# A change to a kernel

A Trainium2 kernel in raw Bass. Each change is traced through the code before it is run; then its result is given, and at the end why.

## The inputs

From the reference program:

~~~python
D_MODEL = 1024
BATCH = 1
SEQ = 512
DEPTH = 2
D_FF = 2816
MLA_HEADS = 4
MLA_NOPE_DIM = 64
MLA_ROPE_DIM = 32
MLA_V_DIM = 64
MLA_Q_LORA = 256
MLA_KV_LORA = 128
DIFF_HEADS = 4
DIFF_QK_DIM = 32
DIFF_V_DIM = 64
NSA_HEADS = 8
NSA_GROUPS = 2
NSA_DK = 64
NSA_DV = 64
CMP_BLOCK = 32
CMP_STRIDE = 16
CMP_HIDDEN = 256
SEL_BLOCK = 64
SEL_TOPK = 16
WINDOW = 512
NSA_Q_BLOCK = 64
ATTN_Q_BLOCK = 128
ROPE_THETA = 10000.0
EPS = 1e-6
NEG = -1e30
FORCE = 1e4
D_MIX = MLA_HEADS * MLA_V_DIM + DIFF_HEADS * DIFF_V_DIM + NSA_HEADS * NSA_DV
IN_SPLITS = (
    MLA_Q_LORA,
    MLA_KV_LORA,
    MLA_ROPE_DIM,
    DIFF_HEADS * 2 * DIFF_QK_DIM,
    DIFF_HEADS * 2 * DIFF_QK_DIM,
    DIFF_HEADS * DIFF_V_DIM,
    NSA_HEADS * NSA_DK,
    3 * 2 * NSA_GROUPS * NSA_DK,
    NSA_HEADS * 3,
)
N_IN = sum(IN_SPLITS)
DEPTH_2 = 1
GRID_W = 64
CTX_LEN = 256
RET_HEADS = 4
RET_DK = 128
RET_DV = 128
RET_CHUNK = 128
GLA_HEADS = 4
GLA_DK = 64
GLA_DV = 128
GLA_RANK = 16
GLA_TAU = 16.0
def setup_inputs(seed=0):
    out = dict(first_inputs(seed))
    for name, value in second_inputs(seed + 1).items():
        if name != "x":
            out[name + "_2"] = value
    return out
def setup_inputs(seed=0):
    import zlib
    import numpy as np
    out = dict(_drawn_inputs(seed))
    spreads = {}
    factors = {'ffn_norm_g': 3.142,
     'mix_norm_g': 2.919,
     'mla_q_norm_g': 8.0,
     'mla_kv_norm_g': 8.0,
     'diff_norm_g': 5.53,
     'nsa_cmp_pos': 8.0,
     'nsa_cmp_b1': 8.0,
     'nsa_gate_b': 8.0,
     'norm1_w_2': 6.953,
     'norm2_w_2': 2.717,
     'ret_norm_w_2': 8.0,
     'gla_norm_w_2': 7.958,
     'norm3_w_2': 7.591}
    for name, (base, spread) in spreads.items():
        noise = np.random.default_rng([zlib.crc32(name.encode()), seed]).standard_normal(out[name].shape)
        drawn = base * np.exp(spread * noise) if base else spread * noise
        out[name] = jnp.asarray(drawn.astype(out[name].dtype))
    for name, factor in factors.items():
        out[name] = (out[name] * factor).astype(out[name].dtype)
    return out
~~~

## The kernel

This version passes the check below. Parts that the changes do not touch are left out, as marked.

~~~python
from contextlib import ExitStack
import numpy as np
import concourse.bass as bass
from concourse import mybir
F32 = mybir.dt.float32
F32R = mybir.dt.float32r
BF16 = mybir.dt.bfloat16
ALU = mybir.AluOpType
ACT = mybir.ActivationFunctionType
AX_X = mybir.AxisListType.X
P = 128
D = 1024
KD = D // P
T = 512
TT = T // P
# ... lines 16 to 29 left out
NSA_H, NSA_G = 8, 2
DV = 64
CMP_BLOCK, CMP_STRIDE, CMP_HID = 32, 16, 256
NC = (T - CMP_BLOCK) // CMP_STRIDE + 1
# ... lines 34 to 63 left out
UNIT_MAPS = ([[("mla", h, 0), ("mla", h + 1, 0)] for h in (0, 2)]
             + [[("diff", h, m), ("diff", h + 1, m)] for h in (0, 2) for m in range(2)]
             + [[(kind, c, 0), (kind, NSA_H // NSA_G + (c ^ 1), 0)] for c in range(NSA_H // NSA_G) for kind in ("slc", "win")])
UN = len(UNIT_MAPS)
# ... lines 68 to 74 stand in the diff
COND_M = 32
assert len(ADA_AT) == ADA_SLOTS // 2 and max(ADA_AT) + 1 < NU + 5 and ADA_SLOTS % ADA_RING == 0 and ADA_K * COND_M == P
AT_CMP, AT_CMP_EXP, AT_CMP_TURN, AT_FIRST, AT_ROOT, AT_DIFF, AT_LAST = 1, 2, 6, 10, 12, 13, 4
X_LAG, O_LAG = 3, 4
SCORE_ORDER, TURN_ORDER = [], []
for _t in range(NU + X_LAG):
    _i, _s = divmod(_t, UN)
# ... lines 82 to 93 left out
GLA_H, GLA_DK, GLA_RANK, GLA_TAU = 4, 64, 16, 16.0
# ... lines 95 to 97 left out
IN_2 = dict(zip(("rq", "rk", "rv", "rg", "gq", "gk", "gv", "gg", "gates"),
                (int(v) for v in np.cumsum((0, 512, 512, 512, 512, 256, 256, 512, 512 + 2 * GLA_RANK - P)))))
IN_2.update(rk_ctx=IN_2["rk"], gk_ctx=IN_2["gk"])
GATE_ROW = P - 2 * GLA_RANK
SLOTS_2 = []
for _kind, _slots in (("rk", 4), ("rq", 4), ("rk_ctx", 4), ("rv", 4), ("gk", 2), ("gq", 2), ("gk_ctx", 2), ("gv", 4),
                      ("gates", 2), ("rg", 4), ("gg", 4)):
    for _j in range(_slots):
        _wide = {"rk_ctx": (2, 4 * P), "rv": (2, 4 * P), "gv": (2, 4 * P), "gk_ctx": (4, 2 * P), "gates": (4, P)}
# ... lines 107 to 110 left out
for _s, (_kind, _j, _k0, _nk, _n) in enumerate(SLOTS_2):
# ... lines 112 to 117 left out
    else:
        OUTS_2.append((_s, _kind, _j, 0, _tiles % 4))
        _tiles += 1
        if _kind == "gates":
# ... lines 122 to 137 left out
GATE_HALVES = (slice(0, (TT + TCT) // 2), slice((TT + TCT) // 2, TT + TCT))
# ... lines 139 to 142 left out
    def __init__(self, sem, per_layer, start=0):
        self.sem, self.per_layer, self.start = sem, per_layer, start
    def __call__(self, layer, n):
        return self.sem, layer * self.per_layer + (self.start + n)
def build(nc, a, out):
    ctx = ExitStack()
    with ctx:
# ... lines 150 to 165 left out
        h_hi = put("h_hi", [P, KD, T], F32R)
# ... lines 167 to 174 left out
        ones = put("ones", [P, P])
# ... lines 176 to 185 left out
        cmp_any = put("cmp_any", [P, 1])
# ... lines 187 to 224 left out
        q_nsa = put("q_nsa", [P, 4, T])
# ... lines 226 to 237 left out
        gates = put("gates", [P, TT, 3 * NSA_H])
# ... lines 239 to 241 left out
        cmp_mask = put("cmp_mask", [P, TT, NC])
        cmp_hid = put("cmp_hid", [P, 2, 2, 2, NC])
        k_cmp = put("k_cmp", [P, NC])
        neg_max = put("neg_max", [P, MAPS])
        exp_sum = put("exp_sum", [P, MAPS])
        scaled_inv = put("scaled_inv", [P, MAPS])
        cmp_stats = put("cmp_stats", [P, 3, NSA_H])
# ... lines 249 to 296 left out
        def over(name, shape, at, dt=F32):
# ... lines 298 to 324 left out
        psum = ctx.enter_context(nc.psum_tensor("psum", [P, 8, 512], F32))
# ... lines 326 to 388 left out
        probs_t_dve = signal("probs_t_dve", NU)
# ... lines 390 to 392 left out
        ada_read = signal("ada_read", ADA_SLOTS)
        ada_turned = signal("ada_turned", ADA_SLOTS // 2)
        cmp_step = signal("cmp_step", 7 * TT + 2)
# ... lines 396 to 401 left out
        diff_std = signal("diff_std", 2 * TT)
# ... lines 403 to 522 left out
        def _(sp):
            sp.dma_start(ident[:], a["c_ident"]).then_inc(x_rows_loaded, 16)
            sp.dma_start(x_rows[:], a["x"][0].rearrange("(t p) d -> p t d", p=P)).then_inc(x_rows_loaded, 16)
            sp.dma_start(ones[:], a["c_ones"]).then_inc(consts_loaded, 16)
# ... lines 527 to 544 left out
            sp.dma_start(cmp_any[:], a["c_cmp_any"]).then_inc(consts_loaded, 16)
# ... lines 546 to 566 left out
            def mixer(layer):
# ... lines 568 to 571 left out
                def load_params():
                    sp.wait_ge(*x_updated(layer, MIX_Y0))
                    for dst, src in (
                            (cmp_mask[:], a["c_cmp_mask"]),
# ... lines 576 to 664 left out
            for way, name in enumerate(("f", "b")):
                at = slice(way * 2 * P, (way + 1) * 2 * P)
# ... lines 667 to 688 left out
        def _(pool):
            for i in range(SLOTS):
                nc.gpsimd.memset(w_raw[:, i, :], 0.0).then_inc(lo_ready, 1)
            def low(turn):
                for i in range(SLOTS):
                    pool.wait_ge(hi_ready, turn * SLOTS + (i + 1))
                    nc.gpsimd.tensor_tensor(w_lo[:, i, :], w_raw[:, i, :], w_hi[:, i, :].bitcast(F32),
# ... lines 696 to 712 stand in the diff
                        pool.wait_ge(*cmp_step(layer, 2 + 7 * i + 7))
                        pool.wait_ge(*cmp_exp(layer, i + 1))
                        nc.gpsimd.tensor_tensor(cmp_p[:, :, 0:NC], cmp_p[:, :, 0:NC],
                                                cmp_stats[:, 2, :].rearrange("p (h o) -> p h o", o=1).broadcast_to([P, NSA_H, NC]),
# ... lines 717 to 727 left out
        def _(act):
# ... lines 729 to 815 left out
            def mixer_projections(layer):
# ... lines 817 to 827 left out
                def hidden(v):
                    act.wait_ge(*hid_turned(layer, v + 1))
                    for half in range(2):
                        last = nc.scalar.activation(cmp_hid[:, v, half, :, :], psum[:, 6, half * 64:(half + 1) * 64].rearrange("p (g n) -> p g n", g=2)[:, :, 0:NC],
# ... lines 832 to 883 left out
                for s in range(N_T, ROW_S0):
                    if s == ROW_S0 - 1:
                        act.wait_ge(*turn_read(layer, GATE_EVENT))
                        nc.scalar.activation(gates[:], gates[:], ACT.Exp, scale=-1.0).then_inc(gate_exp.sem, 1)
# ... lines 888 to 903 left out
                nc.scalar.activation(k_cmp[:], psum[:, 4, 0:NC], ACT.Copy)
                act.wait_ge(*lam_step(layer, 3))
                for r in range(4):
                    last = nc.scalar.activation(v_cmp[32 * r:32 * r + NC, :, r * DV:(r + 1) * DV],
                                                psum[32 * r:32 * r + NC, 5, 0:2 * DV].rearrange("p (g d) -> p g d", g=2), ACT.Copy)
# ... lines 909 to 917 left out
                    nc.scalar.activation(v_diff[:, t, :], bank[:, 0:2 * P], ACT.Copy)
                    nc.scalar.activation(v_slc[:, t, :], bank[:, 2 * P:3 * P], ACT.Copy)
                    copy(v_win[:, t, :], bank[:, 3 * P:4 * P])
                next_split(PROJ_SLOTS - 1)
# ... lines 922 to 928 stand in the diff
                    u = t - X_LAG
                    if u >= 0:
# ... lines 931 to 948 stand in the diff
                        if step == AT_LAST and i:
                            last_high(i - 1)
                        if step == AT_FIRST:
                            act.wait_ge(*o_done(layer, i * UN + FIRST_NSA))
                            if i:
                                act.wait_ge(*diff_sum(layer, i))
                            nc.scalar.activation(diff_sq[:], psum[:, 6, 2 * P:4 * P], ACT.Square).then_inc(diff_std.sem, 1)
                            nc.scalar.activation(h_hi[:, 0:2, at], psum[:, 6, 0:2 * P].rearrange("p (c q) -> p c q", c=2),
                                                 ACT.Copy).then_inc(o_hi_ready.sem, 1)
                        if step == AT_ROOT:
# ... lines 959 to 961 left out
                            nc.scalar.activation(diff_root[:], psum[:, 6, 0:2 * P], ACT.Sqrt, bias=eps[:, 0:1], scale=1.0 / DV).then_inc(diff_std.sem, 1)
                        if step == AT_DIFF:
                            act.wait_ge(*diff_step(layer, 3 * i + 3))
                            nc.scalar.activation(h_hi[:, 2:4, at], diff_out[:].rearrange("p (c q) -> p c q", c=2), ACT.Copy).then_inc(o_hi_ready.sem, 1)
# ... lines 966 to 974 left out
            rows = [(x_lat, 0, T)]
            for c in range(KD - 1):
                square(0, 0, 0, c, rows)
# ... lines 978 to 983 left out
            with act.Fori(0, DEPTH) as layer:
                xg_high(layer, 0, 0, KD - 1, lambda c: next_gains[:, c:c + 1])
                norm_statistics(layer, 0, 0, rows, KD - 1, 5)
                late_ffn(layer, FFN_S0[0], FFN_N0[0], lambda c: square(layer, 1, MIX_Y0, c, rows))
                norm_statistics(layer, 1, MIX_Y0, rows, KD - 1)
                norm_high(layer, 1, [(h_hi, 0, T)])
# ... lines 990 to 993 left out
                norm_statistics(layer, 2, FFN_Y0[1], rows, KD - 1, 5)
                def next_norm(c):
                    xg_high(layer + 1, 0, 0, c, lambda c: next_gains[:, c:c + 1])
                    square(layer + 1, 0, 0, c, rows)
                late_ffn(layer, FFN_S0[1], FFN_N0[1], next_norm)
            xg_high(LAST, 0, 0, KD - 1, lambda c: next_gains[:, c:c + 1])
            norm_statistics(LAST, 0, 0, rows, KD - 1)
# ... lines 1001 to 1003 left out
            norm_high(LAST, 0, [(h_hi, 0, T), (h_ctx_hi, T, C)], lambda c, g: mod[:, g, c:c + 1])
            ffn(LAST, S_FFN1, 0, BOTH, lambda c: square(LAST, 2, Y_MIX2, c, both))
            norm_statistics(LAST, 2, Y_MIX2, both, KD - 1)
            norm_high(LAST, 1, [(h_hi, 0, T), (h_ctx_hi, T, C)], lambda c, g: mod[:, g, 3 * KD + c:3 * KD + c + 1])
            ropes = plain = 0
            for s in range(len(SLOTS_2)):
                outs = [o for o in OUTS_2 if o[0] == s]
                turn, pos = slot_of(LAST, S_MIX2 + s)
                for i, (_, kind, j, t, b) in enumerate(outs):
                    bank = psum[:, b, :]
                    if i == len(outs) - 1 or kind == "gates":
# ... lines 1015 to 1027 left out
                    elif kind in ("gates", "gates_ctx"):
                        at = slice(0, T) if kind == "gates" else slice(T, TC)
# ... lines 1030 to 1078 left out
            def copy_states(t):
                nonlocal copies
                for way in range(2):
# ... lines 1082 to 1086 left out
                    for r in range(2):
                        rows = slice(GLA_DK * r, GLA_DK * (r + 1))
                        last = nc.scalar.activation(gla_state[rows, way, :, slot, :],
                                                    psum[rows, 6 + way, :].rearrange("p (q r e) -> p q r e", q=PAIRS, r=2)[:, :, r, :], ACT.Copy)
# ... lines 1091 to 1103 left out
            for b in range(4):
                at = slice(b * 512, (b + 1) * 512)
# ... lines 1106 to 1118 left out
            for h in range(2 * RET_H + 2):
# ... lines 1120 to 1137 left out
                if g >= 0:
                    act.wait_ge(merged, g + 1)
                    o = rq[:, g, :] if g < RET_H else rk[:, g - RET_H, :]
                    nc.scalar.activation(h_hi[:, g, :], o, ACT.Copy).then_inc(merge_hi, 1)
# ... lines 1142 to 1157 left out
        def _(dve):
# ... lines 1159 to 1179 left out
            def inverse_root(layer, v, groups, bank=0, done=True):
# ... lines 1181 to 1185 left out
                nc.vector.scalar_tensor_tensor(rstd[:, 0:o + n], squares[:, 0, 0:o + n], 1.5, rstd[:, 0:o + n], ALU.add, ALU.mult).then_inc(rstd_ready.sem, 1)
# ... lines 1187 to 1204 left out
            nc.vector.tensor_reduce(cond_sum[:], ident[:].rearrange("p (k m) -> p m k", m=COND_M)[:, 0:2, :], AX_X, ALU.add).then_inc(cond_ready, 1)
# ... lines 1206 to 1229 left out
            def ffn(layer, s, f, y, groups, gate_scale, then):
                width = groups[-1][0] + groups[-1][2]
                for part, (f0, nf) in enumerate(PARTS):
# ... lines 1233 to 1246 left out
                    for c in range(KD):
                        turn, pos = slot_of(layer, s + c)
                        dve.wait_ge(slot_used, turn * SLOTS + (SLOTS + pos + 1))
                        for g, (o, x, n) in enumerate(groups):
                            acc = psum[:, 6 + c % 2, 0:n] if g == 0 else psum[:, 2 + 3 * (c % 2), 0:n]
                            last = nc.vector.scalar_tensor_tensor(x_lat[:, c, :] if g == 0 else x_ctx[:, c, :], acc,
                                                                  gate_scale(c, g), x_lat[:, c, :] if g == 0 else x_ctx[:, c, :],
                                                                  ALU.mult, ALU.add)
# ... lines 1255 to 1259 left out
            def late_ffn(layer, v, s, f, y, then):
                inverse_root(layer, v, [(0, T)], 5, False)
                for part, (f0, nf) in enumerate(PARTS):
# ... lines 1263 to 1280 left out
                    for c in range(KD):
                        turn, pos = slot_of(layer, s + c)
                        dve.wait_ge(slot_used, turn * SLOTS + (SLOTS + pos + 1))
                        nc.vector.scalar_tensor_tensor(x_lat[:, c, :], psum[:, 6 + c % 2, :], 0.5, x_lat[:, c, :], ALU.mult, ALU.add).then_inc(x_updated.sem, 1)
# ... lines 1285 to 1288 left out
            def mixer_projections(layer):
                events, ropes, aux_v = 0, 0, 0
                def roped_tile(x, rows, dsts):
                    nonlocal events, ropes
                    r0, n, dim = rows
# ... lines 1294 to 1303 left out
                    for dst in dsts:
                        last = nc.vector.tensor_tensor(dst, normed[r0:r0 + n, 0, 0:T], normed[r0:r0 + n, 1, 0:T], ALU.add)
                    last.then_inc(roped.sem, 1)
                    ropes += 1
                def block_taps(v):
# ... lines 1309 to 1313 left out
                    def place(g, odd, x):
                        rows = slice(DV * odd, DV * (odd + 1))
                        for b in range(CMP_BLOCK // CMP_STRIDE):
                            half = CMP_STRIDE // 2
                            pos = pos_cols[rows, v * CMP_BLOCK + b * CMP_STRIDE:v * CMP_BLOCK + (b + 1) * CMP_STRIDE]
                            last = nc.vector.tensor_tensor(
                                taps[rows, g, b * half:(b + 1) * half, 0:NC].rearrange("p j n -> p n j"),
                                x[rows, b * CMP_STRIDE:(b + NC) * CMP_STRIDE].rearrange("p (n j o) -> p n j o", j=half, o=2)[:, :, :, odd],
                                pos.rearrange("p (a j o) -> p a j o", a=1, o=2)[:, :, :, odd].broadcast_to([DV, NC, half]), ALU.add)
# ... lines 1323 to 1329 left out
                nc.vector.memset(taps[:, :, :, NC:CMP_BLOCK], 0.0)
# ... lines 1331 to 1335 left out
                nc.vector.tensor_reduce(lam_stats[:, 0:2], products, AX_X, ALU.add).then_inc(lam_step.sem, 1)
# ... lines 1337 to 1361 left out
                places = {"nq": lambda j: q_nsa[:, j, :], "ks": lambda j: k_slc[:], "kw": lambda j: k_win[:],
# ... lines 1363 to 1373 left out
                nc.vector.tensor_tensor(gates[:], psum[:, 2 + events % 2, :].rearrange("p (t n) -> p t n", t=TT)[:, :, GATE_AT:P],
                                        gate_bias[:].rearrange("p (o n) -> p o n", o=1).broadcast_to([P, TT, 3 * NSA_H]),
                                        ALU.add).then_inc(turn_read.sem, 1)
# ... lines 1377 to 1381 left out
                nc.vector.tensor_scalar(gates[:], gates[:], 1.0, None, ALU.add).then_inc(gate_step.sem, 1)
                dve.wait_ge(*gate_step(layer, 1))
                nc.vector.reciprocal(gates[:], gates[:]).then_inc(gate_step.sem, 1)
            def cmp_softmax(layer, i):
                n = 2 + 7 * i
                scores = cmp_p[:, :, 0:NC]
                def wide(x):
                    return x.rearrange("p (h o) -> p h o", o=1).broadcast_to([P, NSA_H, NC])
                dve.wait_ge(*scores_done(layer, SCORE_AT["cmp", i] + 1))
                if i:
# ... lines 1392 to 1398 stand in the diff
                dve.wait_ge(*cmp_step(layer, n + 2))
                nc.vector.tensor_tensor(scores, scores, wide(cmp_stats[:, 0, :]), ALU.subtract).then_inc(cmp_step.sem, 1)
            def cmp_sums(layer, i):
                n = 2 + 7 * i
                dve.wait_ge(*cmp_exp(layer, i + 1))
                nc.vector.tensor_reduce(cmp_stats[:, 1, :], cmp_p[:, :, 0:NC], AX_X, ALU.add).then_inc(cmp_step.sem, 1)
                dve.wait_ge(*cmp_step(layer, n + 4))
# ... lines 1406 to 1414 stand in the diff
                if i:
                    dve.wait_ge(*o_done(layer, (i - 1) * UN + FIRST_NSA + 7))
# ... lines 1417 to 1423 stand in the diff
                nc.vector.memset(cmp_p[:], 0.0).then_inc(cmp_step.sem, 1)
                dve.wait_ge(*cmp_step(layer, 1))
                nc.vector.memset(cmp_stats[:], 0.0).then_inc(cmp_step.sem, 1)
                dve.wait_ge(*cmp_step(layer, 2))
                for t in range(NU + O_LAG + 1):
                    i, step = divmod(t, UN)
# ... lines 1430 to 1443 stand in the diff
                        dve.wait_ge(*exp_ready(layer, u + 1))
                        cols = slice(2 * u, 2 * u + 2)
                        nc.vector.reciprocal(scaled_inv[:, cols], exp_sum[:, cols]).then_inc(factor_ready.sem, 1)
                    if t - 1 in ADA_AT:
                        n = ADA_AT[t - 1]
                        dve.wait_ge(*ada_turned(layer, n + 1))
                        at = bass.ds(layer * ADA_SLOTS + 2 * n, 2)
# ... lines 1451 to 1457 stand in the diff
                            cmp_softmax(layer, i)
                        if step == AT_CMP_EXP:
                            cmp_sums(layer, i)
                        if step == AT_LAST and i:
                            last_low(i - 1)
                        if step == AT_FIRST:
# ... lines 1464 to 1467 left out
                            nc.vector.tensor_tensor(h_lo[:, 0:2, at], psum[:, 6, 0:2 * P].rearrange("p (c q) -> p c q", c=2),
                                                    h_hi[:, 0:2, at].bitcast(F32), ALU.subtract).then_inc(o_lo_ready.sem, 1)
                        if step == AT_ROOT:
                            dve.wait_ge(*diff_std(layer, 2 * i + 2))
# ... lines 1472 to 1477 left out
                        if step == AT_DIFF:
                            dve.wait_ge(*o_hi_ready(layer, 3 * i + 2))
                            nc.vector.tensor_tensor(h_lo[:, 2:4, at], diff_out[:].rearrange("p (c q) -> p c q", c=2),
                                                    h_hi[:, 2:4, at].bitcast(F32), ALU.subtract).then_inc(o_lo_ready.sem, 1)
# ... lines 1482 to 1488 left out
            def mixer_output(layer):
                for c in range(KD):
                    turn, pos = slot_of(layer, OUT_S0 + c)
                    dve.wait_ge(slot_used, turn * SLOTS + (SLOTS + pos + 1))
                    nc.vector.tensor_tensor(x_lat[:, c, :], psum[:, 6 + c % 2, :], x_lat[:, c, :], ALU.add).then_inc(x_updated.sem, 1)
# ... lines 1494 to 1499 left out
            with dve.Fori(0, DEPTH) as layer:
# ... lines 1501 to 1507 left out
                lats = [(x_lat, 0, T, h_hi, h_lo)]
# ... lines 1509 to 1531 left out
            for n in range(3):
                nc.vector.scalar_tensor_tensor(mod_gain[:, n], mod[:, :, (3 * n + 1) * KD:(3 * n + 2) * KD].rearrange("p g c -> p c g"), 1.0,
                                               gains_2[:, ROW_NORM + n * KD:ROW_NORM + (n + 1) * KD].rearrange("p (c o) -> p c o", o=1).broadcast_to([P, KD, 2]),
                                               ALU.add, ALU.mult)
# ... lines 1536 to 1541 left out
            both = [(x_lat, 0, T, h_hi, h_lo), (x_ctx, T, C, h_ctx_hi, h_ctx_lo)]
# ... lines 1543 to 1547 left out
            for r in range(2 * RET_H):
# ... lines 1549 to 1555 left out
                nc.vector.tensor_tensor(dst[:, r % RET_H, :], normed[:, 0, 0:T], normed[:, 1, 0:T], ALU.add).then_inc(roped_2, 1)
# ... lines 1557 to 1560 left out
            steps = 2
            def next_step(op):
                nonlocal steps
                op.then_inc(log_step, 1)
                steps += 1
                dve.wait_ge(log_step, steps)
            dve.wait_ge(log_step, 2)
            next_step(nc.vector.tensor_scalar(s, u, 2.0, None, ALU.add))
# ... lines 1569 to 1572 left out
            for k in range(15, 1, -2):
                next_step(nc.vector.scalar_tensor_tensor(a0, a0, 1.0 / k, s2, ALU.add, ALU.mult))
            next_step(nc.vector.scalar_tensor_tensor(a0, a0, 1.0, s, ALU.add, ALU.mult))
            next_step(nc.vector.tensor_scalar(a0, a0, -2.0, None, ALU.mult))
            next_step(nc.vector.scalar_tensor_tensor(lg, flat, 0.0, a0, ALU.min, ALU.add))
            dve.wait_ge(block2_loaded, 32)
            nc.vector.tensor_tensor(key_decay[:], key_pos[:].rearrange("p w (t o) -> p w t o", o=1).broadcast_to([P, 2, TCT, RET_H]),
                                    log_decay[:].rearrange("p w (o h) -> p w o h", o=1).broadcast_to([P, 2, TCT, RET_H]), ALU.mult).then_inc(key_step, 1)
# ... lines 1581 to 1583 left out
            for way in range(2):
                for t in range(TCT):
                    last = nc.vector.tensor_tensor(ctx_keys[:, way, t, :].rearrange("p (h d) -> p h d", h=RET_H),
                                                   rk_ctx[:, t, :].rearrange("p (h d) -> p h d", h=RET_H),
                                                   key_decay[:, way, t, :].rearrange("p (h o) -> p h o", o=1).broadcast_to([P, RET_H, RET_DK]), ALU.mult)
            last.then_inc(ctx_keys_ready, 1)
            for half, tiles in enumerate(GATE_HALVES):
                for t in range(tiles.start, tiles.stop):
                    dve.wait_ge(gate_done, t + 1)
                    nc.vector.tensor_tensor(log_gates[:, t, :], psum[:, 6 + t % 2, :], gate_b[:], ALU.add).then_inc(gate_read, 1)
# ... lines 1594 to 1597 left out
            for way in range(2):
                side = distance[:, STRIP + way * P:STRIP + (way + 1) * P].rearrange("p (o n) -> p o n", o=1).broadcast_to([P, RET_H, P])
# ... lines 1600 to 1602 left out
            nc.vector.tensor_tensor(strip[:, :, MID:MID + P], strip_mid[:, 0], strip_mid[:, 1], ALU.add).then_inc(strip_ready, 1)
# ... lines 1604 to 1608 left out
            for h in range(RET_H):
# ... lines 1610 to 1615 left out
                nc.vector.tensor_tensor(q_dec[:], q_dec[:], rq[:, h:h + 1, :].broadcast_to([P, 2, T]), ALU.mult).then_inc(q_dec_ready, 1)
            for t in range(TT + TCT):
# ... lines 1618 to 1621 left out
                nc.vector.tensor_tensor(gk_dec[:, t % 2], gk_dec[:, t % 2], keys.broadcast_to([P, 2, 2 * P]), ALU.mult).then_inc(gk_dec_ready, 1)
# ... lines 1623 to 1643 left out
            def gla_factors(n, c, p):
# ... lines 1645 to 1650 left out
                nc.vector.tensor_tensor(f[:, LEVELS + 1:2 * LEVELS + 1, :], f[:, LEVELS + 1:2 * LEVELS + 1, :],
                                        gk[:, p:p + 1, at].broadcast_to([P, LEVELS, P]), ALU.mult).then_inc(factors_ready, 1)
# ... lines 1653 to 1663 left out
            def centre(h):
                dve.wait_ge(mean_done, h + 1)
                nc.vector.scalar_tensor_tensor(rq[:, h, :], psum[:, h % 2, :], -1.0 / P, rq[:, h, :], ALU.mult, ALU.add).then_inc(centred, 1)
            def merge_low(h):
                dve.wait_ge(merge_hi, h + 1)
                o = rq[:, h, :] if h < RET_H else rk[:, h - RET_H, :]
                nc.vector.tensor_tensor(h_lo[:, h, :], o, h_hi[:, h, :].bitcast(F32), ALU.subtract).then_inc(merge_lo, 1)
# ... lines 1671 to 1679 left out
            for h in range(2 * RET_H):
                o = rq[:, h, :] if h < RET_H else rk[:, h - RET_H, :]
                dve.wait_ge(merge_std, 2 * h + 2)
                nc.vector.scalar_tensor_tensor(gk[:, h % 2, :], psum[:, 2 + h % 2, :], P * EPS, gk[:, h % 2, :], ALU.add, ALU.mult).then_inc(merge_inv, 1)
# ... lines 1684 to 1695 left out
            for c in range(KD):
                turn, pos = slot_of(LAST, S_MIX2 + len(SLOTS_2) + c)
                dve.wait_ge(slot_used, turn * SLOTS + (SLOTS + pos + 1))
                nc.vector.scalar_tensor_tensor(x_lat[:, c, :], psum[:, 6 + c % 2, :], res[:, 1, c, 0:1], x_lat[:, c, :], ALU.mult, ALU.add).then_inc(x_updated.sem, 1)
# ... lines 1700 to 1705 left out
        def _(pe):
# ... lines 1707 to 1764 left out
            def late_ffn(layer, v, s, f, y):
                def gate_and_up(turn, tile, i, first=False):
                    pe.wait_ge(*gated_ready(layer, tile - 1))
                    for u in range(2):
                        pe.wait_ge(lo_ready, turn * SLOTS + (SLOTS + 2 * i + u + 1))
                        dense(2 * i + u, 0, KD, [xg], [psum[:, 3 * i + u, :]], rows_ready(layer, v) if first and u == 0 else None).then_inc(slot_used, 1)
                        if first and u == 0:
# ... lines 1772 to 1792 left out
            def mixer_projections(layer):
# ... lines 1794 to 1806 left out
                def latent_sums(n):
# ... lines 1808 to 1810 left out
                    for c in chunks:
                        last = nc.tensor.matmul(psum[:, b, :], ones[:], flat[:, c * T:(c + 1) * T], start=c == chunks[0], stop=c == chunks[-1])
                    last.then_inc(latent_sum.sem, 1)
                def rotation(item, x, rows, m):
# ... lines 1815 to 1817 left out
                    nc.tensor.matmul(psum[rows, b, :], rotate[rows, m, rows], x, start=True, stop=True).then_inc(rotated.sem, 1)
                    ropes += 1
                def rotate_tile(s):
                    kind = TILES[s][0]
                    rotation(s, rope_in[:, ropes % 2, :], slice(0, P), 0 if kind in ("kr", "dq", "dk") else 1)
# ... lines 1823 to 1869 left out
                for n in range(LATE_ITEMS):
# ... lines 1871 to 1887 left out
                    else:
                        for t in range(2):
                            tok = slice((2 * (n - 2 * MLA_H) + t) * P, (2 * (n - 2 * MLA_H) + t + 1) * P)
# ... lines 1891 to 1902 left out
                    if 1 <= n <= MLA_H:
                        rotation(N_T + n - 1, q_mla[0:MLA_QK, n - 1, :], slice(0, MLA_QK), 0)
                pe.wait_ge(*hid_ready(layer, 2))
                for g in range(2):
                    for half in range(2):
                        nc.tensor.matmul(psum[DV * g:DV * (g + 1), 4, 0:NC], cmp_w2[:, 0, half, :], cmp_hid[:, 0, half, g, :],
                                         start=half == 0, stop=half == 1)
                for r in range(4):
                    for g in range(2):
                        for half in range(2):
                            last = nc.tensor.matmul(psum[32 * r:32 * r + NC, 5, g * DV:(g + 1) * DV], cmp_hid[:, 1, half, g, :],
# ... lines 1914 to 1916 left out
                for q in range(N_R):
                    weights(ROW_S0 + q)
                    pos = (ROW_S0 + q) % SLOTS
                    for t in range(TT):
                        for k in range(ROW_K):
                            for m, (x, w) in enumerate(((h_hi, w_hi), (h_hi, w_lo), (h_lo, w_hi))):
# ... lines 1923 to 1928 left out
            def attention(layer):
# ... lines 1930 to 1933 left out
                pe.wait_ge(cond_ready, 2)
                for t in range(NU + O_LAG + 1):
                    i, step = divmod(t, UN)
                    if t < NU:
# ... lines 1938 to 1948 stand in the diff
                        if step == AT_CMP:
                            pe.wait_ge(*scores_read(layer, SCORE_AT["cmp", i] - 2))
                            for c in range(NSA_H // NSA_G):
# ... lines 1952 to 1958 stand in the diff
                        pe.wait_ge(*ada_read(layer, 2 * n + 1))
                        for b in range(2):
                            at = (2 + b) * P
                            last = nc.tensor.matmul(psum[:, ada_bank(n), at:at + 2], mod_rows[:, b * P:(b + 1) * P], cond_sum[:], start=True, stop=True)
                        last.then_inc(ada_turned.sem, 1)
                    u = t - X_LAG
                    if 0 <= u < NU:
                        pe.wait_ge(*probs_ready(layer, u + 1))
                        x = TURN_AT["unit", u]
                        for m in range(2):
                            if x and m == 0:
# ... lines 1970 to 1976 stand in the diff
                        if step == AT_CMP_TURN:
                            pe.wait_ge(*cmp_scaled(layer, i + 1))
                            pe.wait_ge(*first_turn_read(layer, TURN_AT["cmp", i] - 1))
                            for g in range(NSA_G):
# ... lines 1981 to 1983 left out
                        if step == AT_FIRST:
# ... lines 1985 to 1987 left out
                            n = sum(at <= t for at in ADA_STEPS)
                            if n:
                                pe.wait_ge(*ada_read(layer, 2 * n))
                    if t < NU and step == AT_FIRST + 1:
                        pe.wait_ge(*diff_std(layer, 2 * i + 1))
                        pe.wait_ge(*diff_step(layer, 3 * i + 1))
                        pe.wait_ge(*o_lo_ready(layer, 3 * i + 1))
                    u = t - O_LAG
                    if 0 <= u < NU:
                        j, at = divmod(u, UN)
                        pe.wait_ge(*probs_t_act(layer, u + 1))
                        pe.wait_ge(*probs_t_dve(layer, u + 1))
                        if at == 0 and j:
                            pe.wait_ge(*diff_std(layer, 2 * j))
                            pe.wait_ge(*ada_read(layer, 2 * sum(n <= t for n in ADA_STEPS)))
                        for kind, h, _ in UNIT_MAPS[at]:
# ... lines 2004 to 2017 stand in the diff
                            rows = slice(half * DV, (half + 1) * DV)
                            last = nc.tensor.matmul(psum[rows, 6, 0:2 * P], ones[rows, rows], diff_sq[rows, :], start=True, stop=True)
                        last.then_inc(diff_sum.sem, 1)
                    if t in ADA_AT:
# ... lines 2022 to 2024 left out
                        if i:
                            pe.wait_ge(*(diff_std(layer, 2 * i) if ada_bank(n) == 6 else o_lo_ready(layer, 3 * i)))
# ... lines 2027 to 2041 left out
            lat, xg = halves(h_hi, h_lo), halves(xg_hi, xg_lo)
# ... lines 2043 to 2070 left out
            rows_of = {False: (h_hi, h_lo), True: (h_ctx_hi, h_ctx_lo)}
            for s, (kind, j, k0, nk, cols) in enumerate(SLOTS_2):
# ... lines 2073 to 2075 left out
                final = next(i for i in range(s, len(SLOTS_2)) if SLOTS_2[i][2] + SLOTS_2[i][3] == KD)
                outs = [n for n, o in enumerate(OUTS_2) if o[0] == final]
# ... lines 2078 to 2082 left out
                elif kind == "gates":
# ... lines 2084 to 2104 left out
            for way in range(2):
                for h in range(RET_H):
                    cols = slice(h * P, (h + 1) * P)
# ... lines 2108 to 2145 left out
            for t in range(TT + TCT):
                for way in range(2):
                    for p in range(PAIRS):
                        d = (t * 2 + way) * PAIRS + p
                        last = nc.tensor.matmul(psum[:, 2, 2 * d:2 * d + 2], log_gates[:, t, (way * PAIRS + p) * P:(way * PAIRS + p + 1) * P], ones[:, 0:2],
# ... lines 2151 to 2179 left out
            def gla_sums(n, c, p):
                if n:
                    pe.wait_ge(factor_exp, n)
                for b in range(4):
                    at = slice(b * 512, (b + 1) * 512)
# ... lines 2185 to 2192 left out
            def gla_scores(n, c, p, half):
# ... lines 2194 to 2198 left out
                for i in range(4):
                    level = 4 * half + i
                    for r in range(2):
                        rows = slice(GLA_DK * r, GLA_DK * (r + 1))
# ... lines 2203 to 2206 left out
            def gla_output(n, c, p):
# ... lines 2208 to 2210 left out
                for r in range(2):
                    rows = slice(GLA_DK * r, GLA_DK * (r + 1))
# ... lines 2213 to 2217 left out
            def mean(h):
                nc.tensor.matmul(psum[:, h % 2, :], ones[:], rq[:, h, :], start=True, stop=True).then_inc(mean_done, 1)
# ... lines 2220 to 2235 left out
            for h in range(2 * RET_H + 1):
# ... lines 2237 to 2240 left out
                if g >= 0:
# ... lines 2242 to 2244 left out
                    nc.tensor.matmul(psum[:, 2 + g % 2, :], ones[:], squares[:, g % 2, 0:T], start=True, stop=True).then_inc(merge_sum, 1)
# ... lines 2246 to 2263 left out
def rope_table(dim):
    inv = np.float32(10000.0) ** (-np.arange(0, dim, 2, dtype=np.float32) / np.float32(dim))
    ang = (np.arange(T, dtype=np.float32)[:, None] * inv[None, :]).astype(np.float32)
    rows = np.arange(P) % (dim // 2)
# ... lines 2268 to 2342 left out
~~~

## The check

Each version is built for the chip and then run in the instruction-level simulator with its race detector on. The run must end, and the outputs must be finite and agree with the reference within bounds. A version can fail by a data race, a semaphore race, a deadlock, NaN or inf, wrong values, a read of memory that it has not written, or a refusal by the build. The simulator fills memory that was never written with NaN and refuses most reads of bytes that still belong to an earlier tile.

## Change 1, to the kernel above

~~~diff
--- before.py
+++ after.py
@@ -68,7 +68,8 @@
 NU = UN * TT
 MAPS = 2 * NU
 FIRST_NSA = 2 + DIFF_H
-ADA_STEPS = [UN * i + at for i, steps in enumerate(((6, 8), (1, 5, 7, 9), (1, 3, 5, 7, 9), (1, 3, 5, 7, 9), (1, 3))) for at in steps]
+TILE_AT = tuple(range(TT))[::-1]
+ADA_STEPS = [UN * i + at for i, steps in enumerate(((0, 2, 5, 7, 9), (1, 3, 5, 7, 9), (1, 3, 5, 7, 9), (1, 5, 8))) for at in steps]
 ADA_AT = {t: n for n, t in enumerate(ADA_STEPS)}
 ADA_K = KD // 2
 ADA_RING = 3
@@ -696,17 +697,18 @@
                                             ALU.subtract).then_inc(lo_ready, 1)
             def attention(layer):
                 for u in range(NU):
-                    n = (u // UN + 1) * P
+                    tile = TILE_AT[u // UN]
+                    n = (tile + 1) * P
                     pool.wait_ge(*factor_ready(layer, u + 1))
                     for m, (kind, h, second) in enumerate(UNIT_MAPS[u % UN]):
                         rows, inv = probs[:, u % 3, m, 0:n], scaled_inv[:, 2 * u + m:2 * u + m + 1]
                         if kind in ("slc", "win"):
                             at = 3 * h + (1 if kind == "slc" else 2)
-                            last = nc.gpsimd.tensor_scalar(rows, rows, inv, gates[:, u // UN, at:at + 1], ALU.mult, ALU.mult)
+                            last = nc.gpsimd.tensor_scalar(rows, rows, inv, gates[:, tile, at:at + 1], ALU.mult, ALU.mult)
                         elif second:
                             last = nc.gpsimd.tensor_scalar(rows, rows, inv, lam_stats[:, 4:5], ALU.mult, ALU.mult)
                         else:
-                            last = nc.gpsimd.tensor_scalar(rows, rows, inv, None, ALU.mult)
+                            last = nc.gpsimd.tensor_scalar(rows, rows, inv, ones[:, 0:1], ALU.mult, ALU.mult)
                     last.then_inc(probs_ready.sem, 1)
                     if u % UN == AT_CMP_EXP + 1:
                         i = u // UN
@@ -922,7 +924,7 @@
             def attention(layer):
                 def last_high(i):
                     act.wait_ge(*o_done(layer, (i + 1) * UN))
-                    nc.scalar.activation(h_hi[:, 4:8, i * P:(i + 1) * P], psum[:, 7, :].rearrange("p (c q) -> p c q", c=4),
+                    nc.scalar.activation(h_hi[:, 4:8, TILE_AT[i] * P:(TILE_AT[i] + 1) * P], psum[:, 7, :].rearrange("p (c q) -> p c q", c=4),
                                          ACT.Copy).then_inc(o_hi_ready.sem, 1)
                 for t in range(NU + X_LAG):
                     i, step = divmod(t, UN)
@@ -931,18 +933,19 @@
                         act.wait_ge(*probs_turned(layer, 2 * u + 1))
                         if u >= 2:
                             act.wait_ge(*o_done(layer, u - 1))
-                        n = (u // UN + 1) * P
+                        n = (TILE_AT[u // UN] + 1) * P
                         nc.scalar.activation(probs_t[u % 2][:, 0, 0:n], psum[:, 4, 0:n], ACT.Copy).then_inc(probs_t_act.sem, 1)
                     if t < NU:
                         act.wait_ge(*max_ready(layer, t + 1))
-                        n = (i + 1) * P
+                        tile = TILE_AT[i]
+                        n = (tile + 1) * P
                         for m in range(2):
                             if m and u >= 0:
                                 act.wait_ge(*probs_turned(layer, 2 * u + 2))
                             last = nc.scalar.activation(probs[:, t % 3, m, 0:n], psum[:, score_banks(("unit", t)) + m, 0:n], ACT.Exp,
                                                         bias=neg_max[:, 2 * t + m:2 * t + m + 1], accum_out=exp_sum[:, 2 * t + m:2 * t + m + 1])
                         last.then_inc(exp_ready.sem, 1)
-                        at = slice(i * P, (i + 1) * P)
+                        at = slice(tile * P, (tile + 1) * P)
                         if step == AT_CMP_EXP:
                             act.wait_ge(*cmp_step(layer, 2 + 7 * i + 3))
                             nc.scalar.activation(cmp_p[:, :, 0:NC], cmp_p[:, :, 0:NC], ACT.Exp).then_inc(cmp_exp.sem, 1)
@@ -1392,7 +1395,7 @@
                     dve.wait_ge(*cmp_turned(layer, i))
                 for g in range(NSA_G):
                     last = nc.vector.tensor_tensor(scores[:, 4 * g:4 * g + 4, :], psum[:, score_banks(("cmp", i)) + g, 0:4 * CMP_BLOCK].rearrange("p (h n) -> p h n", h=4)[:, :, 0:NC],
-                                                   cmp_mask[:, i, :].rearrange("p (o n) -> p o n", o=1).broadcast_to([P, 4, NC]), ALU.add)
+                                                   cmp_mask[:, TILE_AT[i], :].rearrange("p (o n) -> p o n", o=1).broadcast_to([P, 4, NC]), ALU.add)
                 last.then_inc(cmp_step.sem, 1)
                 dve.wait_ge(*cmp_step(layer, n + 1))
                 nc.vector.tensor_reduce(cmp_stats[:, 0, :], scores, AX_X, ALU.max).then_inc(cmp_step.sem, 1)
@@ -1406,9 +1409,9 @@
                 nc.vector.reciprocal(cmp_stats[:, 1, :], cmp_stats[:, 1, :]).then_inc(cmp_step.sem, 1)
                 dve.wait_ge(*cmp_step(layer, n + 5))
                 nc.vector.tensor_tensor(cmp_stats[:, 2, :], cmp_stats[:, 1, :],
-                                        gates[:, i, :].rearrange("p (h b) -> p h b", b=3)[:, :, 0], ALU.mult).then_inc(cmp_step.sem, 1)
+                                        gates[:, TILE_AT[i], :].rearrange("p (h b) -> p h b", b=3)[:, :, 0], ALU.mult).then_inc(cmp_step.sem, 1)
                 dve.wait_ge(*cmp_step(layer, n + 6))
-                nc.vector.tensor_scalar(cmp_stats[:, 2, :], cmp_stats[:, 2, :], cmp_any[:, 0:1] if i == 0 else 1.0, None,
+                nc.vector.tensor_scalar(cmp_stats[:, 2, :], cmp_stats[:, 2, :], cmp_any[:, 0:1] if TILE_AT[i] == 0 else 1.0, None,
                                         ALU.mult).then_inc(cmp_step.sem, 1)
             def cmp_turn(layer, i):
                 dve.wait_ge(*cmp_turned(layer, i + 1))
@@ -1417,7 +1420,7 @@
                 nc.vector.tensor_copy(cmp_pt[:], psum[:, 4, 0:2 * P].rearrange("p (g q) -> p g q", g=2)).then_inc(cmp_pt_ready.sem, 1)
             def attention(layer):
                 def last_low(i):
-                    at = slice(i * P, (i + 1) * P)
+                    at = slice(TILE_AT[i] * P, (TILE_AT[i] + 1) * P)
                     dve.wait_ge(*o_hi_ready(layer, 3 * i + 3))
                     nc.vector.tensor_tensor(h_lo[:, 4:8, at], psum[:, 7, :].rearrange("p (c q) -> p c q", c=4),
                                             h_hi[:, 4:8, at].bitcast(F32), ALU.subtract).then_inc(o_lo_ready.sem, 1)
@@ -1430,14 +1433,14 @@
                     if t < NU:
                         b = score_banks(("unit", t))
                         dve.wait_ge(*scores_done(layer, SCORE_AT["unit", t] + 1))
-                        nc.vector.tensor_reduce(neg_max[:, 2 * t:2 * t + 2], psum[:, b:b + 2, 0:(i + 1) * P], AX_X, ALU.max,
+                        nc.vector.tensor_reduce(neg_max[:, 2 * t:2 * t + 2], psum[:, b:b + 2, 0:(TILE_AT[i] + 1) * P], AX_X, ALU.max,
                                                 negate=True).then_inc(max_ready.sem, 1)
                     u = t - X_LAG
                     if 0 <= u < NU:
                         dve.wait_ge(*probs_turned(layer, 2 * u + 2))
                         if u >= 2:
                             dve.wait_ge(*o_done(layer, u - 1))
-                        n = (u // UN + 1) * P
+                        n = (TILE_AT[u // UN] + 1) * P
                         nc.vector.tensor_copy(probs_t[u % 2][:, 1, 0:n], psum[:, 5, 0:n]).then_inc(probs_t_dve.sem, 1)
                     u = t - 1
                     if 0 <= u < NU:
@@ -1451,7 +1454,7 @@
                         nc.vector.tensor_tensor(mod[:, :, at], psum[:, ada_bank(n), 2 * P:4 * P].rearrange("p (a g) -> p g a", a=2)[:, 0:2, :], mod[:, :, at],
                                                 ALU.add).then_inc(ada_read.sem, 1)
                     if t < NU:
-                        at = slice(i * P, (i + 1) * P)
+                        at = slice(TILE_AT[i] * P, (TILE_AT[i] + 1) * P)
                         if step == AT_CMP_TURN:
                             cmp_turn(layer, i)
                         if step == AT_CMP:
@@ -1938,11 +1941,12 @@
                         v = SCORE_AT["unit", t]
                         if v >= 2:
                             pe.wait_ge(*scores_read(layer, v - 2))
-                        n = (i + 1) * P
+                        tile = TILE_AT[i]
+                        n = (tile + 1) * P
                         banks = [psum[:, score_banks(("unit", t)) + m, :] for m in range(2)]
                         for m, head in enumerate(UNIT_MAPS[step]):
                             q, k, _ = key_values(*head)
-                            nc.tensor.matmul(banks[m][:, 0:n], q(slice(i * P, (i + 1) * P)), k(n), start=True, stop=False)
+                            nc.tensor.matmul(banks[m][:, 0:n], q(slice(tile * P, (tile + 1) * P)), k(n), start=True, stop=False)
                         for m in range(2):
                             last = nc.tensor.matmul(banks[m][:, n - P:n], ident_b[:], causal_b[:], start=False, stop=True)
                         last.then_inc(scores_done.sem, 1)
@@ -1952,7 +1956,7 @@
                                 for g in range(NSA_G):
                                     rows = slice(DV * g, DV * (g + 1))
                                     last = nc.tensor.matmul(psum[:, score_banks(("cmp", i)) + g, c * CMP_BLOCK:c * CMP_BLOCK + NC],
-                                                            q_nsa[rows, c, i * P:(i + 1) * P], k_cmp[rows, :], start=True, stop=True)
+                                                            q_nsa[rows, c, tile * P:(tile + 1) * P], k_cmp[rows, :], start=True, stop=True)
                             last.then_inc(scores_done.sem, 1)
                     if t - 1 in ADA_AT:
                         n = ADA_AT[t - 1]
@@ -1970,7 +1974,7 @@
                                 pe.wait_ge(*first_turn_read(layer, x - 1))
                             if u and m == 1:
                                 pe.wait_ge(*probs_t_dve(layer, u))
-                            for b in range(u // UN + 1):
+                            for b in range(TILE_AT[u // UN] + 1):
                                 last = nc.tensor.transpose(psum[:, 4 + m, b * P:(b + 1) * P], probs[:, u % 3, m, b * P:(b + 1) * P], ident[:])
                             last.then_inc(probs_turned.sem, 1)
                     if t < NU:
@@ -2004,14 +2008,14 @@
                             if kind == "slc":
                                 g, c = h // 4, h % 4
                                 nc.tensor.matmul(o_place(kind, h), v_cmp[:, g, c * DV:(c + 1) * DV], cmp_pt[:, g, :], start=True, stop=False)
-                        for b in range(j + 1):
+                        for b in range(TILE_AT[j] + 1):
                             for x, head in enumerate(UNIT_MAPS[at]):
                                 kind, h, m = head
                                 _, _, v = key_values(*head)
                                 first = kind == "mla" or kind == "diff" and m == 0
                                 final = kind in ("mla", "win") or kind == "diff" and m == 1
                                 last = nc.tensor.matmul(o_place(kind, h), v(b), probs_t[u % 2][:, x, b * P:(b + 1) * P],
-                                                        start=first and b == 0, stop=final and b == j)
+                                                        start=first and b == 0, stop=final and b == TILE_AT[j])
                         last.then_inc(o_done.sem, 1)
                     if t < NU and step == AT_FIRST + 1:
                         for half in range(2):
~~~

### Trace

1. The hunks in order.
 - Constants: adds `TILE_AT` = (3,2,1,0) and a new `ADA_STEPS`.
 - Pool: `n`, the `gates` tile and the second scalar `ones[:, 0:1]`.
 - ACT: `last_high` columns of `h_hi`, the `probs_t` width, the `probs` width, `at`.
 - DVE cmp softmax: the `cmp_mask`, `gates` and `cmp_any` indices.
 - DVE attention: `last_low` columns, the max width over score banks, the `probs_t` width in bank 5, `at`.
 - PE: score width and query columns, cmp query columns, transpose count into banks 4 and 5, O-product count and stop flag into banks 6 and 7.

2. Sizes. `UNIT_MAPS` has 2 + 4 + 8 = 14 lists, so UN = 14, NU = 56, FIRST_NSA = 6. The old steps number 2+4+5+5+2 = 18 and the new ones 5+5+5+3 = 18, so the assert on `len(ADA_AT)` still agrees. The largest new step is 42+8 = 50, and 51 < 61 holds. The new absolute steps are 0, 2, 5, 7, 9, 15, 17, ... 50. The old first ones were 6, 8, 15.

3. Does `TILE_AT[i]` go out of range? PE and DVE run t up to 60, where i = 4, but the uses of `TILE_AT[i]` sit under `if t < NU:`. The O products use j = u // 14, at most 3. `last_high(i - 1)` is called with i up to 3 in the printed loop. No index error.

4. Do the reversed tiles agree between producers and consumers? Trip t=0: tile 3, n = 512; PE scores use `q(slice(384, 512))` and `k(512)`, causal on 384:512; DVE takes the max over 0:512; ACT exponentiates 0:512; Pool scales 0:512. At t=3 PE transposes four blocks, and ACT and DVE copy 0:512. At t=4 O runs b = 0..3 with stop at b == 3. Middle, t=28: i=2, tile 1, n=256, two blocks. Last, u=55: tile 0, n=128, one block. The widths match on every engine. The cmp path uses tile 3 first, and `cmp_any` applies at i=3, where the tile is 0.

5. The new scalar. `ones[:, 0:1]` is an SBUF column, fp32 like `inv`, so the two pointer scalars share a dtype, which is what the Trainium skill asks of VectorE; its value 1 leaves the product unchanged. `ones` is loaded once by `sp.dma_start(ones[:], a["c_ones"])`. Pool's wait on that load is not printed, but Pool's `factor_ready` follows DVE and PE work; PE's latent sums already multiply by `ones[:]` far earlier in the layer. Legal and filled.

6. Do V blocks exist for b = 3 at t=4? ACT fills `v_diff[:, t, :]` and `v_slc[:, t, :]` before its attention, and PE waits on `probs_t_act(layer, u + 1)`, an increment later on ACT's queue. The helper `copy` for `v_win` is unseen; V of the "win" kind is first read at t=11, later still. No fault shows here.

7. Now the ADA steps and PSUM. The read is `psum[:, ada_bank(n), 2 * P:4 * P]`, and the guard `diff_std(layer, 2 * i) if ada_bank(n) == 6 else o_lo_ready(layer, 3 * i)` shows bank 6 as one case. The other guard waits on the last read of bank 7, so bank 7 is the other. Bank 7 receives NSA products for units 6 to 13, at t = 14j+10 to 14j+17, and is read out at step 4 of the next tile. Steps 1 and 3 of a later tile therefore cannot use bank 7, and steps 5, 7, 9 cannot use bank 6, which holds MLA and differential products from step 4. The definition of `ada_bank` is left out; a choice by step below AT_LAST gives bank 6 for new steps 0 and 2. A special case for the first tile is not excluded by the printed lines.

8. Which wait separates a bank-6 ADA read from the first O product? PE has `if at == 0 and j:` followed by `pe.wait_ge(*ada_read(layer, 2 * sum(n <= t for n in ADA_STEPS)))`. For j = 1 at t = 18 it requires all reads through step 17. For j = 0 the condition is false and neither wait is issued. The old steps 6 and 8 needed none there; steps 0 and 2 do.

9. Is it closed by another wait? Step 2 is n = 1. PE's turn for it is at t=3 (`t - 1 in ADA_AT`): it waits for `ada_read` 2n+1 = 3, writes two small products in the ADA bank and increments `ada_turned`. DVE at t=3 runs: max of unit 3, `probs_t` copy of unit 0 (`probs_t_dve` 1), reciprocal for unit 2 (`factor_ready` 3), and only then waits for `ada_turned` 2 and reads the ADA bank, raising `ada_read` to 4.

10. PE at t=4 waits before O of unit 0:
 - `scores_read(v - 2)` concerns a score set before unit 4, whose max precedes that ADA read.
 - `probs_ready(2)` needs `factor_ready(2)`, from DVE at t=2.
 - `first_turn_read`, and `probs_t_dve(layer, 1)` before the second half, concern unit 0, copied before the ADA read.
 - The O block waits for `probs_t_act` 1 and `probs_t_dve` 1, both before it.
 - 3 is not in `ADA_AT`, so no ADA wait occurs at t=4.
 Nothing makes PE see `ada_read` 4.

11. Consequence: MLA products write bank 6, columns 0:256, with `start=first and b == 0`, while DVE may still be reading bank 6, columns 256:512. The columns differ, yet the Trainium skill states that TensorE writing and VectorE reading one bank in one quadrant at the same time collide, disjoint columns included. The next covering wait is at t=6 or later (PE's step-5 ADA turn), or at AT_FIRST with `ada_read(2 * n)`, after the O products of t=4. The accesses are unordered.

12. Step 0 (n = 0) differs: its read sits in DVE's t=1, before the `probs_t` copy of t=3, so `probs_t_dve` 1 covers it. At t=0 the ADA products themselves start earlier after the projections than before; the wait lines 2022 to 2024 and the row-projection banks are left out, so nothing is concluded there.

13. The later steps: 5, 7, 9 in the first tile are guarded by the AT_FIRST wait before bank 7 is used at t=10. Steps 43, 47 and 50 have `if i:` guards, and t=46 has the j=3 wait. Values remain consistent, as the `mod` column index follows n, not t.

14. Weighing: the reversal of tiles is carried through consistently, and no wrong index or cycle appears. The exposed place is the ADA read of step 2 against the first MLA product at t=4, left open by `if at == 0 and j:`. The doubt is the unseen `ada_bank`; chosen by step it gives bank 6. The forecast is a PSUM bank conflict reported as a data race.

Verdict before the run: it fails with a data race (chance of passing: 27 in 100).

### Result

The version failed with a data race.

~~~text
PsumBankConflict: PSUM bank conflict (core 0): PE WRITE(psum) and the earlier DVE READ(psum) both use PSUM bank 6, partitions 0-31, and nothing orders them: the earlier instruction is DVE instruction #302 and engine PE is only synchronized with DVE instructions through #300.
Prior Instruction I-7257 : DVE TensorTensor out=[dt.float32@mod_74_set:R[DVE_tmp_7262][[144, 128], [72, 2], [1, 2]]] in=[dt.float32@psum_set+3328:[[4096, 128], [1, 2], [128, 2]], dt.float32@mod_74_set:R[DVE_tmp_7262][[144, 128], [72, 2], [1, 2]]] op=AluOpType.add  update:S[ada_read]++1
Current Instruction I-12230 :  PE Matmult wait:S[probs_t_dve]>=R[PE_tmp_12147] out=[dt.float32@psum_set+3072:[[4096, 64], [1, 128]]] in=[dt.float32@probs_t_0_134_set:[[1024, 128], [1, 128]], dt.float32@v_mla_98_set:[[1024, 128], [1, 64]]] start_tensor_calc=True stop_tensor_calc=False tile_size=(128, 64) tile_position=(0, 0) 
~~~

## Trying a fix

Steps 8 to 11 found this fault. Float offset 3328 is bank 6, column 256, the step-2 ADA read; 3072 is column 0, unit 0's product. PE's `probs_t_dve` wait reaches only DVE #300, while the read is #302.

~~~diff
--- before.py
+++ after.py
@@ -2002,6 +2002,7 @@
                         pe.wait_ge(*probs_t_act(layer, u + 1))
                         pe.wait_ge(*probs_t_dve(layer, u + 1))
-                        if at == 0 and j:
-                            pe.wait_ge(*diff_std(layer, 2 * j))
+                        if at == 0:
+                            if j:
+                                pe.wait_ge(*diff_std(layer, 2 * j))
                             pe.wait_ge(*ada_read(layer, 2 * sum(n <= t for n in ADA_STEPS)))
                         for kind, h, _ in UNIT_MAPS[at]:
~~~

At t=4 steps 0 and 2 give `ada_read` 4, raised by DVE at t=3 after PE's turn at t=3, so the wait orders the read before the product and closes no cycle. The next ADA step is 5, so no count is asked early. For j = 1 to 3 both waits stay. The remaining risk is a fault the first one hid, in left-out ADA loads or a later tile; the printed guards for the later steps look complete. Chance of passing: 86 in 100.

The patched version passed the check.

The run confirms that the wait closes the reported conflict and that no further fault shows; the patched version was not run on a chip. The patch cures the fault: `ada_read` 4 is the count that includes the step-2 read. Given up is the overlap of that read with the first O product. The whole change stays.

## Why change 1 failed

The rule is from the Trainium skill's PSUM page: TensorE writing and VectorE reading one bank and quadrant together collide, disjoint columns included. Before the change the first ADA step was 6, so no ADA read of the same layer preceded the O product at t=4, and `if at == 0 and j:` could skip tile 0. A chip would be harmed whenever the two overlap (error 1004, wrong reads); not run there.

The trace in hindsight. The forecast before the first run was right. Steps 8 to 11 decided it, by the right cause.

Step 11 is false in "The next covering wait is at t=6 or later": at t=5 PE waits for `probs_t_dve` 2, both before the second transposes (u = 2) and before the O products (u = 1). DVE raises it in trip t=4, after the ADA read of t=3. The first MLA product at t=4 still precedes it.

Step 8 is false in "steps 0 and 2 do" as far as step 0 goes: DVE reads for step 0 in its trip t=1, before the copy that raises `probs_t_dve` 1, so the printed wait at t=4 already orders that read, as step 12 says. Only step 2 needed the added wait.

Step 7 inferred bank 6 without the left-out `ada_bank`; the message confirms bank 6 for this read. Step 12's doubt about ADA products at t=0 rested on left-out lines; the patched version keeps that schedule and was accepted by the simulator.

To carry over. When a schedule table gains earlier entries, test every wait guarded by a first-iteration exception such as `and j`, and check whether another engine's access to the same PSUM bank and quadrant now falls before the access that the wait guards, with no other wait that orders the two.
